# A change to a kernel

A Trainium2 kernel in Tile. Each change is traced through the code before it is run; then its result is given, and at the end why.

## The inputs

From the reference program:

~~~python
D_MODEL = 1024
BATCH = 1
SEQ = 512
DEPTH = 1
GRID_W = 64
CTX_LEN = 256
EPS = 1e-6
N_MOD = 6
HG_HEADS = 8
HG_DK = 128
HG_DV = 128
HG_WIDTH = HG_HEADS * HG_DK
HG_CHUNK = 32
CONV_WIDTH = D_MODEL
CONV_K = 3
N_HEADS = 16
N_KV_HEADS = 4
HEAD_DIM = 64
GQA_GROUP = N_HEADS // N_KV_HEADS
ATTN_WIDTH = N_HEADS * HEAD_DIM
KV_WIDTH = N_KV_HEADS * HEAD_DIM
Q_BLOCK = 128
ROPE_THETA = 10000.0
ATTN_SCALE = HEAD_DIM ** -0.5
N_BRANCHES = 3
IN_SPLITS = (HG_WIDTH,) * 5 + (CONV_WIDTH,) * 3 + (ATTN_WIDTH, KV_WIDTH, KV_WIDTH) + (D_MODEL,) * N_BRANCHES
IN_WIDTH = 5 * HG_WIDTH + 3 * CONV_WIDTH + ATTN_WIDTH + 2 * KV_WIDTH + N_BRANCHES * D_MODEL
N_EXPERTS = 16
EXPERT_FF = 1024
CAPACITY_FACTOR = 2
DEPTH_2 = 2
N_MIXERS = 2
N_LAYERS_A = (DEPTH_2 + 1) // 2
N_LAYERS_B = DEPTH_2 // 2
MLA_HEADS = 8
QK_NOPE = 128
QK_ROPE = 64
V_DIM = 128
Q_LORA = 384
KV_LORA = 256
SWA_HEADS = 16
SWA_KV_HEADS = 4
SWA_HEAD_DIM = 64
WINDOW = 128
D_FF = 4 * D_MODEL
BLOCK_Q = 128
def setup_inputs(seed=0):
    out = dict(first_inputs(seed))
    for name, value in second_inputs(seed + 1).items():
        if name != "x":
            out[name + "_2"] = value
    return out
def setup_inputs(seed=0):
    import zlib
    import numpy as np
    out = dict(_drawn_inputs(seed))
    spreads = {}
    factors = {'ctx': 6.885,
     'c_ctx': 2.835,
     'norm2_g': 2.966,
     'hg_norm_g': 4.711,
     'q_norm_g': 8.0,
     'k_norm_g': 8.0,
     'g_mix_2': 6.463,
     'mla_g_q_2': 8.0,
     'mla_g_kv_2': 8.0,
     'swa_b_qkv_2': 8.0,
     'swa_sinks_2': 145.909,
     'swa_b_o_2': 31.294}
    for name, (base, spread) in spreads.items():
        noise = np.random.default_rng([zlib.crc32(name.encode()), seed]).standard_normal(out[name].shape)
        drawn = base * np.exp(spread * noise) if base else spread * noise
        out[name] = jnp.asarray(drawn.astype(out[name].dtype))
    for name, factor in factors.items():
        out[name] = (out[name] * factor).astype(out[name].dtype)
    return out
~~~

## The kernel

This version passes the check below. Parts that the changes do not touch are left out, as marked.

~~~python
from contextlib import ExitStack
from itertools import islice
import numpy as np
import concourse.bass as bass
import concourse.tile as tile
from concourse import mybir
from concourse._compat import with_exitstack
F32 = mybir.dt.float32
F32R = mybir.dt.float32r
I32 = mybir.dt.int32
U8 = mybir.dt.uint8
AF = mybir.ActivationFunctionType
OP = mybir.AluOpType
AX = mybir.AxisListType
PSUM = bass.MemoryType.PSUM
D = 1024
S = 512
CTX = 256
ALL, HALVES = slice(0, S), (slice(0, S // 2), slice(S // 2, S))
KT = 8
# ... lines 21 to 27 stand in the diff
    f = np.float32
    rows = S // 64
    row = np.repeat(np.arange(rows), 64).astype(f)
    col = np.tile(np.arange(64), rows).astype(f)
    inv = np.power(f(10000.0), -np.arange(0, 32, 2, dtype=f) / f(32)).astype(f)
    ang = np.concatenate([row[:, None] * inv, col[:, None] * inv], axis=-1).astype(f)
    p = np.arange(128)
    pair = (p % 64) // 2
    rope = np.stack([np.cos(ang.astype(np.float64)).astype(f)[:, pair].T,
                     np.sin(ang.astype(np.float64)).astype(f)[:, pair].T], axis=1)
    perm = np.zeros((128, 2, 128), f)
    for m in range(128):
        perm[m ^ 1, 0, m] = -1.0 if m % 2 == 0 else 1.0
        perm[m ^ 32, 1, m] = -1.0 if (m % 64) < 32 else 1.0
    sel = np.zeros((128, 128), f)
    for q in range(128):
        sel[q, q % 32] = 1.0
    dist = 128 + p[:, None] - np.arange(256)[None, :]
    dist = np.where((dist >= 0) & (dist < 128), dist, 1e32).astype(f)
    inv2 = np.power(f(10000.0), -np.arange(32, dtype=f) / f(32)).astype(f)
    s = np.arange(32)
    masks = [(((s[:, None] // m) ^ (s[None, :] // m)) == 1) for m in (16, 8, 4, 2, 1)]
    masks = np.concatenate([np.tile(x, (4, 1)) for x in masks], axis=1).astype(f)
    eye = np.tile(np.eye(32, dtype=f), (4, 1))
    big = np.concatenate([sel, eye, inv2[p % 32][:, None], (p % 64 + 1)[:, None], perm.reshape(128, -1),
                          dist, rope.reshape(128, -1)], axis=1).astype(f)
    return np.ascontiguousarray(big), np.ascontiguousarray(masks)
N_FEW = 128 + 32 + 2
N_BIG = N_FEW + 256 + 256
class Flow:
    def __init__(self, k, raw_bufs=3, part_bufs=3):
        self.k = k
        self.plan = []
        self.pos = self.loaded = self.parted = 0
        self.nraw, self.nparts, self.bufs = raw_bufs, part_bufs, part_bufs
        self.raw, self.parts = {}, {}
        self.engines = ("act", "dve")
    def add(self, key, w, pieces, rows=None):
        self.plan.append((key, w, pieces, rows))
    def load(self):
        nc, k = self.k.nc, self.k
        _, w, pieces, rows = self.plan[self.loaded]
        r0, r1 = rows or (0, w.shape[0])
        kt = (r1 - r0) // 128
        t = k.p_raw.tile([128, kt, 128], F32, tag="raw", name="raw", bufs=self.nraw)
        o = 0
        for c0, n in pieces:
            nc.sync.dma_start(t[:, :, o:o + n], w[r0:r1, c0:c0 + n].rearrange("(k p) f -> p k f", p=128))
            o += n
        assert o == 128
        self.raw[self.loaded] = t
        self.loaded += 1
    def part(self, pool=None):
        k = self.k
        pool, bufs = (pool, 1) if pool else (k.p_raw, self.bufs)
        t = self.raw.pop(self.parted)
        kt = t.shape[1]
        hi = pool.tile([128, kt, 128], F32R, tag="whi", name="whi", bufs=bufs)
        lo = pool.tile([128, kt, 128], F32R, tag="wlo", name="wlo", bufs=bufs)
        e, f = self.engines
        if isinstance(e, (list, tuple)):
            e = e[self.parted % len(e)]
        if isinstance(f, (list, tuple)):
            f = f[self.parted % len(f)]
# ... lines 92 to 95 left out
    def fill(self, parts=True):
        n, there = len(self.plan), self.loaded
        more = True
        while more:
# ... lines 100 to 114 left out
class Kernel:
# ... lines 116 to 154 left out
    def pool(self, es, name, bufs=1, **kw):
# ... lines 156 to 236 left out
        assert r <= 128
        def turn():
            ps = self.ps(128, "vt")
            nc.tensor.transpose(ps, st, self.ident)
            t = (pin if name == "vec0" else self.pc).tile([128, 128], F32, name=name)
            nc.vector.tensor_copy(t, ps)
            self.v.update({key: t[:, a:a + n] for key, (a, n) in at.items()})
            return t
        return turn
    def condition_vectors(self, pin):
        I = self.I
        self.v = {}
        return self.vectors(pin, "vec0", [("c", I["c"][0], 1), ("c_ctx", I["c_ctx"], 1), ("c_2", I["c_2"][0], 1)])
    def first_vectors(self, pin):
        I = self.I
        return self.vectors(pin, "vec1", [
            ("ada_b", I["ada_b"][0], 1), ("norm1_g", I["norm1_g"][0], 1), ("hg_norm_g", I["hg_norm_g"][0], 1),
            ("conv_w", I["conv_w"][0].rearrange("a b -> (a b)"), 1), ("norm2_g", I["norm2_g"][0], 1)])
    def other_vectors(self):
        I, pin = self.I, self.p_first
        b_ada = I["b_ada_2"].rearrange("a b -> (a b)")
        return [self.vectors(pin, "vec2", [
            ("final_norm_g", I["final_norm_g"], 1), ("g_final_2", I["g_final_2"], 1),
            ("g_mix_2", I["g_mix_2"].rearrange("a b -> (a b)"), 1),
            ("g_mlp_2", I["g_mlp_2"].rearrange("a b -> (a b)"), 1),
            ("g_q", I["mla_g_q_2"][0], 1), ("g_kv", I["mla_g_kv_2"][0], 1),
            ("b_qkv", I["swa_b_qkv_2"][0], 1), ("b_o", I["swa_b_o_2"][0], 1),
            ("q_norm_g", I["q_norm_g"][0], 2), ("k_norm_g", I["k_norm_g"][0], 2)]),
            self.vectors(pin, "vec3", [("b_ada_2", b_ada, 1)])]
    def conditions(self, conds):
        self.cs = self.pc.tile([128, KT, 32], F32, name="cs")
        self.nc.vector.memset(self.cs, 0.0)
        self.act(self.cs[:, :, 0:3], conds.rearrange("p (v k) -> p k v", v=3), AF.Silu)
        self.mods = [self.pc.tile([128, 48, 3], F32, name=f"mods{i}") for i in range(3)]
    def first_mods(self, pool, bufs):
        w = self.I["ada_w"][0]
        loads, held = [], []
        def load():
            k = len(loads)
            if k < KT:
                t = pool.tile([128, KT, 2, 128], F32, tag="modw", name="modw", bufs=bufs)
                for q in range(2):
                    c = slice(q * D + k * 128, q * D + k * 128 + 128)
                    self.nc.sync.dma_start(t[:, :, q], w[:, c].rearrange("(k p) f -> p k f", p=128))
                loads.append(t)
        def products(k):
            t, ps = loads[k], self.ps(256, "mod")
            for i in range(KT):
                g = 32 * (i % 4)
                self.mm(ps[g:g + 32, :], self.cs[:, i, :], t[:, i].rearrange("p a b -> p (a b)"), i < 4, i >= 4)
            sb = pool.tile([128, 256], F32, tag="modsum", name="modsum", bufs=2)
            self.copy(sb, ps, "dve")
            held.append(sb)
        def sums(k):
            sb, ps = held.pop(0), self.ps(256, "mod")
            for q in range(2):
                self.mm(ps[:, q * 128:(q + 1) * 128], sb[:, q * 128:(q + 1) * 128], self.sel)
            self.tt(self.mods[0][:, k:k + 9:8, :], ps.rearrange("p (q c) -> p q c", c=128)[:, :, 0:3],
                    self.mod_bias[0][:, k:k + 9:8, None].to_broadcast([128, 2, 3]), OP.add)
        return load, products, sums
    def mod_load(self, pool, tag, bufs, queue):
        i, j = self.mod_later.pop(0)
        t = pool.tile([128, KT, 256], F32, tag=tag, name="modw", bufs=bufs)
# ... lines 300 to 306 stand in the diff
                left[0] -= 1
                ready.append(self.mod_load(pool, "modw", bufs, self.nc.sync))
        def finish():
            i, j, c, s = held.pop(0)
            ps = bank()
            for q in range(2):
                self.mm(ps[:, q * 128:(q + 1) * 128], s[:, q * 128:(q + 1) * 128], self.mean[D])
            self.stt(self.mods[i][:, j:j + 2, c:c + 1], ps.rearrange("p (q c) -> p q c", c=128)[:, 0:2, 0:1],
                     -2.0 * D, self.mod_bias[i][:, j:j + 2, None], OP.mult, OP.add)
        def products(i, j, t, k0, k1, sb):
            c = 2 if i else 0
            for k in range(k0, k1):
                w, x = t[:, k, :], self.cs[:, k, c:c + 1]
                if k:
                    self.stt(sb, w, x, sb, OP.mult, OP.add)
                else:
                    self.ts(sb, w, x, None, OP.mult)
            if k1 == KT:
                held.append((i, j, c, sb))
        def take():
            if now:
                a, *rest = now.pop()
                b = a + KT // cuts
                products(*rest[:3], a, b, rest[3])
                if b < KT:
                    now.append((b, *rest))
                return
            if held and (len(held) == late or not ready and not left[0]):
                finish()
            more()
            if ready:
                sb = pool.tile([128, 256], F32, tag="modsum", name="modsum", bufs=late)
# ... lines 339 to 346 stand in the diff
        self.stt(t, mods[:, chunk * 8:chunk * 8 + 8, col], 1.0, g, OP.add, OP.mult)
        return t
    def rstd(self, pool, ps, n=S, tag="rstd", bufs=2):
        y = pool.tile([128, n], F32, tag=tag, name="rstd", bufs=bufs)
        t = pool.tile([128, n], F32, tag=tag + "t", name="rstd_t", bufs=1)
        return self.rstd_in(y, t, ps)
    def rstd_in(self, y, t, ps, eps=None):
        col, eps = (self.eps2, EPS * EPS) if eps else (self.eps, EPS)
        self.act(y, ps, AF.Ln, scale=-2.0, bias=col)
        self.act(y, y, AF.Exp, scale=-0.5)
        self.tt(t, y, y, OP.mult)
        self.stt(t, ps, -0.5 * eps, t, OP.add, OP.mult)
        self.stt(y, t, 1.5, y, OP.add, OP.mult)
        return y
    def tokens_in(self, pool):
        nc, I = self.nc, self.I
        self.xt = []
        for t in range(6):
            x = pool.tile([128, D], F32, name=f"xt{t}")
            src = I["x"][0, t * 128:(t + 1) * 128, :] if t < 4 else I["ctx"][0, (t - 4) * 128:(t - 3) * 128, :]
            nc.sync.dma_start(x, src)
            self.xt.append(x)
    def tokens_norm(self, pool):
        nc = self.nc
        junk = [pool.tile([128, D], F32, name=f"junk{i}") for i in range(2)]
        sums = []
        def squares(t):
            a, b = self.xt[t:t + 2]
            ss = pool.tile([128, 2], F32, name="ss", bufs=3)
            nc.scalar.activation(junk[0], a, AF.Square, accum_out=ss[:, 0:1])
            nc.vector.scalar_tensor_tensor(junk[1], b, 1.0, b, op0=OP.mult, op1=OP.mult, accum_out=ss[:, 1:2])
            sums.append(ss)
        def scale(t):
            a, b = self.xt[t:t + 2]
            ss = sums.pop(0)
            v, y, u = (pool.tile([128, 2], F32, name=f"ss_{n}", bufs=3) for n in "vyu")
            self.ts(v, ss, 1.0 / D, EPS, OP.mult, OP.add)
            self.act(y, v, AF.Ln)
            self.act(y, y, AF.Exp, scale=-0.5)
            self.tt(u, y, y, OP.mult)
            self.stt(u, u, -0.5, v, OP.mult, OP.mult)
            self.stt(y, u, 1.5, y, OP.add, OP.mult)
            self.act(a, a, AF.Copy, scale=y[:, 0:1])
            self.ts(b, b, y[:, 1:2], None, OP.mult)
        squares(0)
        for t in (0, 2, 4):
            if t < 4:
                squares(t + 2)
            scale(t)
    def tokens_turned(self, k, pool, P):
        nc = self.nc
        x = pool.tile([128, S + CTX], F32, tag="xn", name="xn", bufs=2)
        for t0, n, e in ((0, S, "act"), (4, CTX, "dve")):
            ps = P["tr"].tile([128, S], F32, tag="tr", name="tr")[:, 0:n]
            for t in range(n // 128):
                nc.tensor.transpose(ps[:, t * 128:(t + 1) * 128], self.xt[t0 + t][:, k * 128:(k + 1) * 128], self.ident)
            self.copy(x[:, t0 * 128:t0 * 128 + n], ps, e)
        return x
    def split(self, pool, src, n=S, tag="h", bufs=None, e=("act", "pool")):
        kw = {"bufs": bufs} if bufs else {}
        hi = pool.tile([128, n], F32R, tag=tag + "h", name="hi", **kw)
        lo = pool.tile([128, n], F32R, tag=tag + "l", name="lo", **kw)
        self.copy(hi, src, e[0])
# ... lines 410 to 429 left out
        bufs = 4
# ... lines 431 to 886 left out
    def attn_keys(self, pk):
# ... lines 888 to 910 left out
        def last():
# ... lines 912 to 916 left out
        return lambda: load(0), second, last
# ... lines 918 to 1035 left out
                else:
                    live.append(self.attn_q(j, ps, p, P, qs[j]))
                    next(live[-1])
            first = self.attn_products(P, [("aq", 0), ("aq", 1)], then)
            more = self.attn_products(P, self.attn_order(), then)
            def extra(i, at):
                next(more, None)
                if at == 2:
                    for g in live[-2:]:
                        next(g, None)
            def steps(g, n):
                for _ in range(n):
                    next(g, None)
            steps(first, 10)
            steps(live[0], 2)
            steps(first, 4)
            steps(more, 2)
            steps(live[1], 1)
            steps(more, 1)
            steps(live[0], 1)
            steps(more, 2)
            steps(live[1], 1)
            steps(more, 2)
            steps(live[0], 2)
            steps(more, 6)
            steps(live[1], 1)
            steps(more, 1)
            return self.attn_heads(p, P, qs, extra, pout)
    def merge_plan(self, i):
        I = self.I
        wp = I[("w_proj_a", "w_proj_b", "w_proj_c")[i]][0]
        gate = lambda j: self.flow.add(("gate", i, j), I["w_in"][0], [(9728 + i * 1024 + j * 128, 128)])
        if i == 1:
            for j in range(EARLY, 8):
                gate(j)
        for j in self.merge_order(i):
            if i == 0:
                gate(j)
            self.flow.add(("proj", i, j), wp, [(j * 128, 128)])
    def merge_order(self, i):
        return [*range(EARLY, 8), *range(EARLY)] if i == 1 else range(8)
    def merge(self, i, parts, y, p, work={}, done=None, take=None):
        s = {}
        stored = [j for j in self.merge_order(i) if i and j < self.gates[i].shape[0]]
        loads = iter(stored)
        def gate(j, ps=None):
            s[j] = p.tile([128, S], F32, tag="sg", name="sg", bufs=2 if i == 2 else 3)
            self.act(s[j], ps or self.product(("gate", i, j), self.h), AF.Sigmoid)
        def load():
            for j in islice(loads, 1):
                s[j] = p.tile([128, S], F32, tag="sg", name="sg", bufs=2 if i == 2 else 3)
                self.nc.sync.dma_start(s[j], self.gates[i][j])
        early = (range(1), range(EARLY, 8), ())[i]
        first = [self.product(("gate", i, j), self.h) for j in early[:1]]
        parts = parts()
        first += [self.product(("gate", i, j), self.h) for j in early[1:]]
        for j, ps in zip(early, first):
            gate(j, ps)
        load()
        if i == 2:
            load()
        for n, j in enumerate(self.merge_order(i)):
            if j in stored:
# ... lines 1099 to 1106 stand in the diff
            else:
                self.tt(s[j], s[j], ps, OP.mult)
                self.tt(y[j], y[j], s[j], OP.add)
            s.pop(j)
            if n in work:
                work[n]()
            if n or i == 2:
# ... lines 1114 to 1120 stand in the diff
        for k in range(8):
            x = p.tile([128, S], F32, tag="ld", name="ld", bufs=8)
            self.nc.scalar.dma_start(x, src[k])
            out.append(x)
        return out
    def branch_parts(self, src, pool):
        hi, lo = [], []
        for k in range(8):
            a, b = self.split(pool, src[k], tag=f"br{k}", e=("act", "dve"))
            hi.append(a)
            lo.append(b)
        return hi, lo
    def out_plan(self):
        for j in range(8):
            self.flow.add(("out", j), self.I["w_out"][0], [(j * 128, 128)])
    def mixer_out(self, parts, p, tile, take):
        nc = self.nc
        self.x = []
        src = self.I["x"][0].rearrange("(t p) f -> p t f", p=128)
        xt = []
        def load(j):
            xt.append(p.tile([128, 4, 128], F32, tag="xt", name="xt", bufs=4))
            nc.scalar.dma_start(xt[j], src[:, :, j * 128:(j + 1) * 128])
        def turn(j):
            ps = self.ps()
            for t in range(4):
                nc.tensor.transpose(ps[:, t * 128:(t + 1) * 128], xt[j][:, t, :], self.ident)
            x = self.px.tile([128, S], F32, name=f"res{j}")
            self.act(x, ps, AF.Copy)
            self.x.append(x)
        def done(j, ps):
            self.stt(self.x[j], ps, self.mods[0][:, 16 + j, 0:1], self.x[j], OP.mult, OP.add)
            tile(j)
        for j in range(3):
            load(j)
        for j in range(8):
            ps = self.ps()
            self.lin(self.flow.next(("out", j)), [(ps, *parts)])
            if j + 3 < 8:
                load(j + 3)
            if j >= KT - EXPERT_BUFS[0]:
                self.send_load()
            if j == 0:
                first = ps
                take()
                continue
            if j > 1:
                take()
            if j == 1:
                turn(0)
                turn(1)
                done(0, first)
            if j < 7:
                turn(j + 1)
# ... lines 1175 to 1180 stand in the diff
        held, sums = {}, {}
        new = lambda name: self.pn.tile([128, S], F32, tag="nx", name=name, bufs=5)
        def add(k, c):
            for i, (w, _) in enumerate(weights):
                g = 32 * ((k + 2 * i) % 4)
                self.mm(part[i][g:g + 32, c], w(k), held[k][:, c], k < 4, k >= 4 or k == 3)
        def tile(k, c=ALL):
            if k in (2, 4, 6):
                for i in [i for i in held if i < k]:
                    add(i, ALL)
                    held.pop(i)
            if k == KT - 1:
                add(KT - 2, c)
                if c != HALVES[1]:
                    squares(c)
            else:
                square(k, c)
        def square(k, c):
            if k not in held:
                held[k] = new("nsq")
            self.act(held[k][:, c], self.x[k][:, c], AF.Square)
        def squares(c):
            sums[c.start] = [new("npart") for _ in part]
            for i, (ps, x) in enumerate(zip(part, sums[c.start])):
                self.act(x[:, c], ps[:, c], AF.Copy)
                if i == 0:
                    square(KT - 1, c)
        def total(c=ALL):
            if c == HALVES[1]:
                squares(c)
                yield
            tot = [bank()[:, c] for _ in weights]
            for ps, x, (_, w) in zip(tot, sums[c.start], weights):
                self.mm(ps, self.mean["rep"], x[:, c], True, False)
                self.mm(ps, w, held[KT - 1][:, c], False, True)
            yield tot
        return tile, total
    def norm_rstd(self, tot, name="nrstd", eps=None):
        n = tot.shape[1]
        y = self.pf.tile([128, S], F32, tag=name, name=name, bufs=1)[:, 0:n]
        t = self.pf.tile([128, S], F32, tag="nrstdt", name="nrstd_t", bufs=1)[:, 0:n]
        return self.rstd_in(y, t, tot, eps)
    def halves(self, total, gain):
        c = HALVES[0]
        y = self.norm_rstd(next(total(c))[0])
        early = [self.scaled(k, c, gain, y) for k in range(2)]
        def other():
            tot = total(HALVES[1])
            yield next(tot)
            tot = next(tot)[0]
            yield
            yield self.norm_rstd(tot, "nrstd2")
        return [(c, y, early), (HALVES[1], other(), [])]
    def scaled(self, k, c, gain, y):
        x = self.pn.tile([128, S], F32, tag="nx", name="nx", bufs=5)[:, c]
        self.stt(x, self.x[k][:, c], gain[:, k:k + 1], y, OP.mult, OP.mult)
        return x
    def first_products(self, ph, gain, shift, ys, keys, banks=()):
        parts = self.h = tuple([ph.tile([128, S], F32R, name=f"h{k}{n}") for k in range(KT)] for n in "hl")
        slabs = [self.flow.next(k, False) for k in keys]
        outs = [self.ps(S, k[0]) for k in keys[len(banks):]] + list(banks)
        def split(k, c, x):
            hi = parts[0][k][:, c]
# ... lines 1244 to 1252 left out
        after = None
        for n, (c, y, early) in enumerate(ys):
            y, xs = (after if n else y), list(early)
            for k in range(KT):
                while len(xs) < min(k + 2, KT):
# ... lines 1258 to 1267 left out
    def loads_ahead(self, early):
# ... lines 1269 to 1271 left out
        def more_buffers(pools, last):
            nonlocal buffers, once
            left, once = list(buffers), last
            order = [(p, "ew", m) for p, m in zip((early, *pools), EXPERT_BUFS) for _ in range(m)]
            order += [(self.pxs, "tok", 2)] * 2
            buffers = iter(left + order[EXPERT_BUFS[0]:n] + [(once, "ew", 3)] * 3 + order[n:] + order * 16)
        plan = iter([(pr, m, k) for pr in range(8) for m in ("w_gate", "w_up", "w_down") for k in range(KT)])
        ready, free, once, sent = [], n + 3, None, 0
        def send():
            nonlocal sent
            sent += 1
            for pr, m, k in islice(plan, 1):
# ... lines 1284 to 1294 left out
                ready.append((t, pool is not once))
        def take():
            nonlocal free
            for _ in range(free if free < n else free - sent):
                send()
            t, free = ready.pop(0)
            return t
        self.send_load, self.take_load, self.more_buffers = send, take, more_buffers
    def router(self, pool):
# ... lines 1304 to 1318 left out
        held = {}
        def add(*ks):
            for k in ks:
                sq = held.pop(k)
# ... lines 1323 to 1331 left out
        def tile(k):
# ... lines 1333 to 1338 left out
            held[k] = self.pn.tile([128, S], F32, tag="nx", name="rsq", bufs=5)
            self.act(held[k], self.x[k], AF.Square)
# ... lines 1341 to 1450 left out
    def experts(self, turns, ew, gain, shift, bias, tok, sums, score):
        nc = self.nc
        mods = self.mods[0]
        send, take = self.send_load, self.take_load
        with ew as es:
# ... lines 1456 to 1538 left out
            bank = [P["gu"].tile([128, 2, S], F32, tag="gu", name="gu") for _ in range(2)]
            bank = [bank[i][:, q, :] for q in range(2) for i in range(2)]
            stat, total = self.norm(lambda: bank.pop(0), weights)
# ... lines 1542 to 1582 left out
    def two_weights(self):
# ... lines 1584 to 1590 left out
        last = self.pt.tile([128, 128], F32, name="g2_128")
        self.ts(last, self.mean[D], t[:, KT - 1:KT], None, OP.mult)
        return [(lambda k: w[:, k, :], last), (lambda k: self.ones32, self.mean[D])]
# ... lines 1594 to 1647 left out
    def mla(self, gain, y12, y1):
        mods = self.mods[1]
        with ExitStack() as es:
# ... lines 1651 to 1669 left out
            with ExitStack() as e1:
                bank = lambda: P["o"].tile([128, S], F32, tag="o", name="mod")
                take = self.modulate(self.pool(e1, "modw"), MODS["latent"], 4, bank)
# ... lines 1673 to 1680 left out
        def take(key, ps):
            raw[key] = p.tile([128, S], F32, name="lat_%s%d" % key)
            self.act(raw[key], ps, AF.Copy)
            sq[key] = p.tile([128, S], F32, tag="lsq", name="lsq", bufs=3)
            self.act(sq[key], ps, AF.Square)
# ... lines 1686 to 1733 left out
    def mla_in(self, h, p, P, cq, ckv, cos, sin, st, last):
        x = at = None
        if h % 2:
            st["qr"] = last["qr"]
# ... lines 1738 to 1807 left out
                self.mm(o[:, k * 128:], st[h]["v"][:, k, :], w[:, k, k * 128:], k == 0, k == 3)
            parts[0].append(po.tile([128, S], F32R, name=f"o{h}h"))
            self.act(parts[0][h], o, AF.Copy)
            outs.append(o)
        def low(h):
            parts[1].append(po.tile([128, S], F32R, name=f"o{h}l"))
            self.tt(parts[1][h], outs[h], parts[0][h].bitcast(F32), OP.subtract)
        def prepare(h):
            live.append(self.mla_in(h, p, P, cq, ckv, cos, sin, st[h], st[h - 1]))
        begun = {}
        ahead = self.begin("mo", 2, parts, 7, begun)
        prepare(0)
        next(live[0])
        self.flow.engines = ("act", "pool")
        kr = kr()
        for _ in range(4):
            next(live[0])
        prepare(1)
        next(live[1])
        for s in range(35):
            if s < 32:
                scores(s)
            if 1 <= s < 33:
                normal(s - 1)
            if s in (3, 11, 19) or s in (8, 16, 24):
                prepare((s + 1) // 4 + 1)
            for g in live[-2:]:
                next(g, None)
            if 2 <= s < 34:
                turn(s - 2)
            if s >= 31:
                next(ahead, None)
                next(ahead, None)
            if s >= 6 and s % 4 == 2:
                values((s - 6) // 4)
            if s >= 7 and s % 4 == 3 or s == 34:
                low(s // 4 - 1)
            if s >= 31:
                next(ahead, None)
                next(ahead, None)
            extra(s)
        return parts, begun
    def begin(self, name, n, parts, k, held):
        n_parts = self.flow.nparts
        for a, b in ((0, k), (k, 7)):
            for j in range(n):
                if a == 0:
                    self.flow.nparts = n_parts - j
                    held[j] = self.flow.next((name, j)), self.ps()
                for i in range(a, b):
                    self.lin_part(*held[j], parts, i)
                    yield
        self.flow.nparts = n_parts
    def lin_part(self, slab, ps, parts, i, c=ALL):
        hi, lo = slab
        self.mm(ps, hi[:, i, :], parts[0][i][:, c], i == 0, False)
        self.mm(ps, hi[:, i, :], parts[1][i][:, c], False, False)
        self.mm(ps, lo[:, i, :], parts[0][i][:, c], False, i == 7)
    def all_rest(self, name, parts, held, done, total, gain, take=lambda: None):
        f, two = self.flow, []
        for j in range(KT):
            if j < 6:
                a = 7 if j in held else 0
# ... lines 1871 to 1878 stand in the diff
                f.nparts -= 1
        for c in HALVES:
            for j, slab in two:
                ps = self.ps(S // 2)
                for i in range(8):
                    self.lin_part(slab, ps, parts, i, c)
                    if c.start and (j, i) == (6, 3):
                        gain = gain()
                        ys = self.halves(total, gain)
                if c.start == 0:
                    take()
                elif j == 6:
                    f.fill(3)
                done(j, ps, c)
        f.nparts += 2
        return gain, ys
    def swa_plan(self):
        w, f = self.I["swa_w_qkv_2"][0], self.flow
        for i in range(2):
            f.add(("sk", i), w, [(1024 + i * 128, 128)])
        for i in range(2):
            f.add(("sv", i), w, [(1280 + i * 128, 128)])
        for j in range(8):
            f.add(("sq", j), w, [(j * 128, 128)])
        for j in range(8):
            f.add(("so", j), self.I["swa_w_o_2"][0], [(j * 128, 128)])
    def swa(self, gain, ys):
        nc = self.nc
        mods = self.mods[2]
        with ExitStack() as es:
            with ExitStack() as e1:
                pk, ph, p = self.pool(e1, "swa_keep"), self.pool(e1, "swa_h"), self.pool(e1, "swa")
                sink = pk.tile([128, 2, 16], F32, name="sink")
                src = self.I["swa_sinks_2"]
                nc.sync.dma_start(sink[:, 0, :], bass.AP(tensor=src.tensor, offset=src.offset, ap=[[0, 128], [1, 16]]))
                po = self.pool(es, "swa_o", side="right")
                P = self.banks(es, 2, sc=2, o=2)
                first = self.first_products(ph, gain, mods[:, 0:8, 2], ys, [("sk", 0), ("sk", 1), ("sv", 0)],
                                            [P["o"].tile([128, S], F32, tag="o", name="sv")])
                self.ts(sink[:, 1, :], sink[:, 0, :], -1.0, None, OP.mult)
                bq = pk.tile([128, 8], F32, name="bq8")
                self.ts(bq, self.v["b_qkv"][:, 0:8], 0.125, None, OP.mult)
                kd, vt = self.swa_keys(first, pk, P)
                parts, begun = self.swa_heads(p, P, bq, kd, vt, sink, po)
            with ExitStack() as e1:
                p = self.pool(e1, "swa_out")
                stat, total = self.norm(self.turn_bank)
                bo = self.v["b_o"]
                def done(j, ps, c=ALL):
                    x = self.x[j][:, c]
                    t = p.tile([128, S], F32, tag="so", name="so", bufs=2)[:, c]
                    self.ts(t, ps, bo[:, j:j + 1], mods[:, 16 + j, 2:3], OP.add, OP.mult)
                    self.tt(x, x, t, OP.add)
                    stat(j, c)
                return self.all_rest("so", parts, begun, done, total, lambda: self.ff_gain(1))
    def swa_keys(self, first, pk, P):
        b = self.v["b_qkv"]
        kd, x = [], []
        vt = pk.tile([128, 4, 256], F32, name="svt")
        def take(ps, c):
            x.append(self.pn.tile([128, S], F32, tag="nx", name="kx", bufs=5))
            self.act(x[-1], ps, AF.Identity, bias=b[:, c:c + 1])
        for c, ps in enumerate(first):
# ... lines 1942 to 1948 left out
        def last():
            self.transposed(x[3], vt[:, :, 128:256], 4)
        self.swa_last = last
# ... lines 1952 to 2077 left out
    def ff(self, l, gain, ys):
        mods = self.mods[1 + l]
        with ExitStack() as es:
            p = self.pool(es, "ff")
# ... lines 2082 to 2086 left out
            if not l:
                self.flow.engines = ("act", "pool")
                bank = lambda: P["mod"].tile([128, S], F32, tag="mod", name="mod")
                take = self.modulate(p, MODS["ff"], 2, bank, 2)
# ... lines 2091 to 2154 left out
    def result(self, es):
# ... lines 2156 to 2160 left out
        rows = p.tile([128, 4, D], F32, name="rows")
        ss = p.tile([128, 4, KT], F32, name="row_ss")
        junk = p.tile([128, 128], F32, name="row_sq")
        m = p.tile([128, 4, 4], F32, name="row_m")
        held = []
        def turn(k, tokens):
            c = slice(k * 128, (k + 1) * 128)
            ps = self.turn_bank().rearrange("p (a b) -> p a b", b=128)
            a, b = tokens.start, tokens.stop
            for t in range(a, b):
                nc.tensor.transpose(ps[:, t, :], self.x[k][:, t * 128:(t + 1) * 128], self.ident)
            for t in range(a, b):
                nc.scalar.activation(junk, ps[:, t, :], AF.Square, accum_out=ss[:, t, k:k + 1])
            self.tt(rows[:, a:b, c], ps[:, a:b], g[:, None, c].to_broadcast([128, b - a, 128]), OP.mult)
        def tile(k, c=ALL):
            if held:
                turn(held.pop(), slice(0, 4))
            if k < KT - 1:
                held.append(k)
        def total(c):
            a, b = c.start // 128, c.stop // 128
            turn(KT - 1, slice(a, b))
            v, y, t, s = (m[:, a:b, i] for i in range(4))
            nc.vector.tensor_reduce(m[:, a:b, 3:4], ss[:, a:b], axis=AX.X, op=OP.add)
            self.ts(v, s, 1.0 / D, EPS, OP.mult, OP.add)
            self.act(y, v, AF.Ln)
            self.act(y, y, AF.Exp, scale=-0.5)
            self.tt(t, y, y, OP.mult)
            self.stt(t, t, -0.5, v, OP.mult, OP.mult)
            self.stt(y, t, 1.5, y, OP.add, OP.mult)
            for i in range(a, b):
                if i % 2:
                    self.act(rows[:, i, :], rows[:, i, :], AF.Copy, scale=m[:, i, 1:2])
                else:
                    self.ts(rows[:, i, :], rows[:, i, :], m[:, i, 1:2], None, OP.mult)
                (nc.scalar if i % 2 else nc.sync).dma_start(self.out[0, i * 128:(i + 1) * 128, :], rows[:, i, :])
        return tile, total
    def run(self):
        tc = self.tc
        self.pd = self.ctx.enter_context(tc.tile_pool(name="dram", bufs=1, space=bass.MemoryType.DRAM))
        with ExitStack() as e1:
            eh = e1.enter_context(ExitStack())
            self.p_first = self.pool(eh, "first", side="right")
            self.open_flow(e1, self.plan_1)
            ph = self.pool(eh, "h1", side="right")
            with ExitStack() as ec:
                phc = self.pool(ec, "hc", side="right")
                P = self.banks(ec, 2, z=1, tr=2, g=2)
                self.p_turn = P["tr"]
                with ExitStack() as e2:
                    self.start(ph, phc, self.pool(e2, "in"), P)
                a, b = self.mixers(P)
            py = self.pool(eh, "y", side="right")
            ek = e1.enter_context(ExitStack())
            pk = self.pool(ek, "keys")
            y = [py.tile([128, S], F32, name=f"y{j}") for j in range(8)]
            with ExitStack() as e2:
                pl, pm, p = self.pool(e2, "ld"), self.pool(e2, "branch"), self.pool(e2, "merge")
                P = self.banks(e2, 4, mod=1)
                bank = lambda: P["mod"].tile([128, S], F32, tag="mod", name="mod")
                take = self.modulate(p, MODS["merge"], 2, bank)
                src = [self.loaded(b, pl)]
                first, second, last = self.attn_keys(pk)
# ... lines 2224 to 2230 stand in the diff
            parts = ([], [])
            def split(y):
                for x, z in zip(parts, self.split(pw, y, tag=f"y{len(parts[0])}", e=("act", "dve"))):
                    x.append(z)
            with ExitStack() as e2:
                p = self.pool(e2, "merge")
                P = self.banks(e2, 4, mod=1)
# ... lines 2238 to 2243 stand in the diff
            e5 = self.ctx.enter_context(ExitStack())
            self.pxs = self.pool(e5, "xs", side="right")
            ew = ExitStack()
            with ExitStack() as e2:
                P = self.P = self.banks(e2, 3, st=2, tr=2, mod=1)
                p = self.pool(e2, "modw")
                tile, routed = self.router(p)
                bank = lambda: P["mod"].tile([128, S], F32, tag="mod", name="mod")
                take = self.modulate(p, MODS["out"], 2, bank)
                self.loads_ahead(self.pool(ew, "ew0", side="right"))
                self.mixer_out(parts, p, tile, take)
                routed = routed()
        e4 = self.ctx.enter_context(ExitStack())
        ys = self.experts(e4, ew, *routed)
        e5.close()
        self.p_turn = self.ctx.enter_context(tc.tile_pool(name="ps_turn", bufs=2, space=PSUM, reuse_waits="tile"))
        y = self.mla(*ys)
        e4.close()
        y = self.ff(0, *y)
        y = self.swa(*y)
        self.ff(1, *y)
    def plan_1(self):
        for j in range(8):
            self.mixer_plan(j)
        self.kv_plan()
        self.merge_plan(1)
        self.merge_plan(0)
        self.attn_plan()
        self.merge_plan(2)
        self.out_plan()
    def plan_2(self):
        for l in range(2):
            (self.swa_plan if l else self.mla_plan)()
            self.ff_plan(l)
@with_exitstack
def kernel_body(ctx: ExitStack, tc: tile.TileContext, I, out):
    Kernel(ctx, tc, I, out).run()
_INS = ['x', 'c', 'ctx', 'c_ctx', 'ada_w', 'ada_b', 'norm1_g', 'norm2_g', 'w_in', 'hg_norm_g', 'conv_w',
        'q_norm_g', 'k_norm_g', 'w_proj_a', 'w_proj_b', 'w_proj_c', 'w_out', 'router_w', 'w_gate', 'w_up',
        'w_down', 'final_norm_g', 'c_2', 'positions_2', 'w_ada_2', 'b_ada_2', 'g_mix_2', 'g_mlp_2',
        'mla_w_dq_2', 'mla_g_q_2', 'mla_w_uq_2', 'mla_w_dkv_2', 'mla_g_kv_2', 'mla_w_ukv_2', 'mla_w_o_2',
        'swa_w_qkv_2', 'swa_b_qkv_2', 'swa_sinks_2', 'swa_w_o_2', 'swa_b_o_2', 'w_ff1_2', 'w_ff2_2',
        'g_final_2']
_OUTS = [((1, 512, 1024), 'float32')]
def kernel(**inputs):
    import numpy as _np
    import concourse.bacc as _bacc
    import concourse.tile as _tile
    from concourse import mybir as _mybir
    from concourse.bass_utils import run_bass_kernel_spmd as _run
    nc = _bacc.Bacc("TRN2", target_bir_lowering=False, num_devices=1)
    given = {name: inputs[name] for name in _INS}
    given["c_big"], given["c_masks"] = shape_constants()
    arrays, args = {}, {}
    for name, a in given.items():
        a = _np.ascontiguousarray(a)
        arrays[f"in_{name}_dram"] = a
        args[name] = nc.dram_tensor(f"in_{name}_dram", a.shape, _mybir.dt.from_np(a.dtype), kind="ExternalInput").ap()
    outs = []
    for i, (shape, dtype) in enumerate(_OUTS):
        dt = _mybir.dt.from_np(_np.dtype(dtype))
        outs.append(nc.dram_tensor(f"out_{i}_dram", shape, dt, kind="ExternalOutput").ap())
    with _tile.TileContext(nc) as tc:
# ... lines 2307 to 2309 left out
~~~

## The check

Each version is built for the chip and then run in the instruction-level simulator with its race detector on. The run must end, and the outputs must be finite and agree with the reference within bounds. A version can fail by a data race, a semaphore race, a deadlock, NaN or inf, wrong values, a read of memory that it has not written, or a refusal by the build. The simulator fills memory that was never written with NaN and refuses most reads of bytes that still belong to an earlier tile. Tile gives a tile its slot at its first write; tiles of one tag take their slots in the order in which the code first writes them, while other ready work may be reordered; a deadlock over slots is found when the kernel is built.

## Change 1, to the kernel above

~~~diff
--- before.py
+++ after.py
@@ -21,7 +21,7 @@
 EPS = 1e-6
 NEG = -1e30
 EARLY = 6
-MODS = {"merge": 19, "last": 4, "out": 7, "latent": 6, "ff": 28}
+MODS = {"merge": 16, "last": 7, "out": 7, "latent": 6, "ff": 28}
 EXPERT_BUFS = 6, 4
 EXP_LN = "natural_log_exp_and_others"
 def shape_constants():
@@ -300,7 +300,7 @@
         w = self.I["w_ada_2"][i - 1] if i else self.I["ada_w"][0]
         queue.dma_start(t, w[:, j * 128:j * 128 + 256].rearrange("(k p) f -> p k f", p=128))
         return i, j, t
-    def modulate(self, pool, n, bufs, bank, cuts=1, late=1):
+    def modulate(self, pool, n, bufs, bank, cuts=1, late=2):
         held, ready, left, now = [], [], [n], []
         def more():
             if left[0] and len(ready) < bufs:
@@ -339,8 +339,12 @@
                 now.append((0, *ready.pop(0), sb))
                 if bufs > 1:
                     take()
+        def rest():
+            while held or now or ready or left[0]:
+                take()
         for _ in range(bufs - 1):
             more()
+        take.rest = rest
         return take
     def gain(self, name, g, mods, chunk, col):
         t = self.pc.tile([128, KT], F32, name=name)
@@ -1099,8 +1103,6 @@
                 self.act(s[j], s[j], AF.Sigmoid)
             elif j not in early:
                 gate(j)
-                if take:
-                    take()
             ps = self.product(("proj", i, j), parts)
             if i == 1:
                 self.tt(y[j], s[j], ps, OP.mult)
@@ -1114,7 +1116,7 @@
                 load()
             if done:
                 done(y[j])
-            if take and not (i == 1 and n in (1, 4, 6) or i == 2 and n not in (0, 2, 4, 6, 7)):
+            if take:
                 take()
     def loaded(self, src, p):
         out = []
@@ -1175,6 +1177,7 @@
             done(j, ps)
             if j == 1:
                 take()
+        take.rest()
     def norm(self, bank, weights=None):
         weights = weights or [(lambda k: self.ones32, self.mean[D])]
         part = [bank() for _ in weights]
@@ -1871,8 +1874,7 @@
                 slab, ps = held.pop(j, None) or (f.next((name, j)), self.ps())
                 for i in range(a, 8):
                     self.lin_part(slab, ps, parts, i)
-                if j:
-                    take()
+                take()
                 done(j, ps)
             else:
                 two.append((j, f.next((name, j))))
@@ -2224,7 +2226,7 @@
                 self.merge(1, lambda: self.branch_parts(src[0], pm), y, p,
                            {0: first, 3: second, 4: lambda: src.append(self.loaded(a, pl)), 6: last}, take=take)
                 self.merge(0, lambda: self.branch_parts(src[1], pm), y, p, take=take)
-                take()
+                take.rest()
             c = self.attention(self.pool(eh, "c", side="right"))
             ek.close()
             pw = self.pool(e1, "wout")
@@ -2238,6 +2240,7 @@
                 bank = lambda: P["mod"].tile([128, S], F32, tag="mod", name="mod")
                 take = self.modulate(p, MODS["last"], 2, bank)
                 self.merge(2, lambda: self.branch_parts(c, p), y, p, done=split, take=take)
+                take.rest()
             eh.close()
             self.px = self.pool(self.ctx, "resid", side="right")
             self.pn = self.pool(self.ctx, "norm", side="right")
~~~

### Trace

1. The hunks in order.
 - `MODS`: "merge" 19 to 16, "last" 4 to 7. These are block counts passed to `modulate`.
 - `modulate`: default `late` 1 to 2, which changes the `modsum` buffer count (`bufs=late`) and the finish condition.
 - A new closure `rest`, attached as `take.rest`.
 - `merge`: the `take()` inside the `gate(j)` branch is removed, and the end-of-trip `take` loses its exclusions.
 - `mixer_out`: `take.rest()` at the end.
 - `all_rest`: `if j: take()` becomes `take()`.
 - `run`: `take()` after the two merges becomes `take.rest()`, and `take.rest()` is added after merge 2.

2. Does the total of blocks still match `mod_later`? `mod_load` does `self.mod_later.pop(0)`. Before: 19+4+7+6+28 = 64. After: 16+7+7+6+28 = 64. Columns agree too: `mods` are 48 columns, a block fills two, `first_mods` fills columns 0 to 15 of `mods[0]`, so 16+24+24 = 64 remain. The list is not popped when empty and no block is lost from loading.

3. `late=2` by hand, with `bufs=2` and `cuts=1`. Creation runs `more()` once: one tile ready.
 - Take 1: `held` is empty, `more()` makes two ready, one is popped, `sb` A is used, and the nested `take()` runs `products(0..8)`; `held` = [0].
 - Take 2: `len(held)` is 1, so no finish; `sb` B; `held` = [0,1].
 - Take 3: `len(held) == 2`, so `finish()` reads A with two matmuls, then a third `sb` is requested. It takes A's slot, whose readers already stand earlier in the code.
 
 So the two slots cover one held sum and the new one. Could the third first write wait on something behind itself? The only readers of A are the matmuls of `finish`, whose bank `mod` is freed by the `stt` written in the same `finish`. No cycle is formed.

4. The `modw` slots: `more()` loads only while `len(ready) < bufs`. At take 2 the third tile reuses the slot of block 0, whose eight `stt`/`ts` readers were issued in take 1. Deferring finish does not keep `t` alive, since `held` stores only `(i, j, c, sb)`. The weight-tile rotation is therefore as before.

5. Does `rest` end, and does it drain everything? Its condition is `held or now or ready or left[0]`. If `left[0]` or `ready` is nonzero, `take` loads or consumes a block. If `now` is nonempty, a piece is done. If only `held` is left, `not ready and not left[0]` is true and one is finished per call. Every call shrinks something, so the loop ends with all `mods` columns written.

6. The merge stage, n=16. Merge 1 calls `take` at n=0..7 and merge 0 at n=0..7. Is the call under `if n or i == 2`? The visible text has that `if` ending in a `load()`, with `if done:` and `if take:` after it, so eight calls each if they stand outside. Sixteen calls process blocks 0 to 15, with finishes of 0 to 13; `rest` finishes 14 and 15. If the indentation gave fewer calls, `rest` would still absorb the difference. The count cannot come up short.

7. The stage "last", n=7: merge 2 calls take eight times. Calls 1 to 7 run products and finish 0 to 4; the eighth finishes 5; `rest` finishes 6. The pool `p` and bank `mod` are still open because `take.rest()` is inside the same `with`.

8. Are any `mods` read earlier than they now arrive? Merge delivers 16 instead of 19, then last delivers 7 instead of 4. At `self.router(p)` 23 blocks are complete in both versions. Attention stands between merge 0 and merge 2; its printed lines read no `mods`, and the rest is left out. The first printed reader is `self.mods[0][:, 16 + j, 0:1]` in `mixer_out`, after both drains.

9. The stage "out", n=7: takes occur at j=0, at j=1 after `done`, and at j=2..7, eight in all. Previously 7 products plus one finish needed eight. With `late=2` nine are needed, and `take.rest()` supplies the ninth before `routed = routed()`. `take` there is the function returned by `modulate`, so the attribute exists.

10. The stage "latent", n=6, `bufs=4`: no `rest` is added there. If `all_rest` is given this `take` (the call is left out), the old calls were j=1..5 plus two in the first half: 7 = 6 + 1. The new need is 8: calls 1 to 6 run products and finish 0 to 3, call 7 finishes 4, call 8 finishes 5. The new call at j=0 gives 1+5+2 = 8. `gain()` runs at `c.start and (j, i) == (6, 3)`, in the second half, after both first-half takes. So every column is written before `gain` reads. The swa call passes no `take`; the default lambda makes the j=0 call harmless.

11. The stage "ff", n=28, `cuts=2`: blocks take two calls each, 56 calls, and now two further ones, 58 instead of 57. Are there 58 calls? The loop that calls `take` is left out, and this hunk set adds none. A shortfall would leave columns of the last block, two columns of `mods[2]` in list order, unwritten. No printed line shows a shortfall; this stays open as the main uncertainty.

12. PSUM: back-to-back `finish` calls in `rest` use the single `mod` buffer. The second block's matmuls wait for the first block's `stt` read through the tile release. The Trainium skill says that two engines on one bank and quadrant at once collide; here the slot reuse orders PE write after VectorE read. Operands of the `stt` are unchanged: one PSUM input, and `mod_bias` in SBUF.

13. Space: `modsum` grows from 1 KiB to 2 KiB per partition in the affected pools. The pool totals cannot be formed from the printed lines. The growth is small.

14. The removed `take` in the gate branch carried no wait that `gate` or `product` needs; `s[j]` is written by `act` and read by `tt` with tile dependencies of their own.

15. Weighing: the riskiest new access is the `gain` read after mla, with a finish delayed by one call; it is closed by the unconditional `take()` at j=0, making eight calls before the second half. Other stages are closed by `rest`. What stays open is the call count in `ff` and unsummed space. No printed line produces a fault, so the forecast is that the version passes.

Verdict before the run: it passes the check (chance of passing: 73 in 100).

### Result

The version passed the check. It also gave the right result on a Trainium2 chip.

## Why change 1 passed

A near version read memory that it had not written, or went out of bounds:

~~~text
RuntimeError: Attempt to read data for sbuf tensor mods1_175 (id: 38) accessed memory that's partially uninitialized
~~~

From that version to this one:

~~~diff
--- before.py
+++ after.py
@@ -1875,6 +1875,5 @@
                 for i in range(a, 8):
                     self.lin_part(slab, ps, parts, i)
-                if j:
-                    take()
+                take()
                 done(j, ps)
             else:
~~~

The weak place is the "latent" stage, which gets no `take.rest()`, so its calls alone must drain it. `MODS["latent"]` is 6 and `late` is now 2. `finish()` runs only when `len(held) == late` or when `not ready and not left[0]`. Calls 1 to 6 run the products of blocks 0 to 5, and calls 3 to 6 finish blocks 0 to 3. Blocks 4 and 5 need calls 7 and 8.

In `all_rest` the unconditional `take()` gives six calls for j = 0 to 5, and `if c.start == 0:` gives two more. That makes eight, all before `gain = gain()`, which runs only in the second half.

The near version keeps `if j:`, which gives 5 + 2 = 7. Block 5 then stays in `held`, and its `stt` into `self.mods[i][:, j:j + 2, c:c + 1]` is not issued. Its message, a partially uninitialized read of `mods1_175`, fits those two missing columns. The reading instruction is not named; it is likely the gain taken from `mods[1]`. With the old `late=1`, seven calls were enough, and that protected `if j:` in the kernel before the change.

The rule comes from the code and the message: a stage of n blocks with `cuts=1` and `bufs` above 1 needs n + `late` calls before its columns are read.

The trace in hindsight. The forecast was right. Step 10 decided it: it counted seven calls before, eight needed and eight given, with the gain read later, which is exactly what the near run confirms. No step's conclusion is found false. Step 3 calls the matmuls of `finish` the only readers of A, but `self.stt(sb, w, x, sb, OP.mult, OP.add)` in `products` reads it too; those reads stand earlier in the code, so no cycle follows. Step 10 rested on left-out lines for passing this `take` to `all_rest`; the near message, with only `if j:` differing, supports it. Step 11 left the 58 calls of "ff" open, since that loop is not printed; the pass settles that no unwritten column was read there. Step 13 left the pool totals open; the build accepted them.

To carry over. When a deferred step is put off by one more call, recount for each stage the calls made before the first read against the blocks plus the new delay, above all in a stage without a drain loop.
